# A change to a kernel

A Trainium2 kernel in raw Bass. Each change is traced through the code before it is run; then its result is given, and at the end why.

## The inputs

From the reference program:

~~~python
D_MODEL = 2048
BATCH = 1
SEQ = 256
DEPTH = 1
ATTN_WIDTH = D_MODEL // 2
ATTN_HEAD_DIM = 128
N_ATTN_HEADS = ATTN_WIDTH // ATTN_HEAD_DIM
SSM_WIDTH = D_MODEL - ATTN_WIDTH
SSM_HEAD_DIM = 64
N_SSM_HEADS = SSM_WIDTH // SSM_HEAD_DIM
N_SSM_GROUPS = 2
SSM_HEADS_PER_GROUP = N_SSM_HEADS // N_SSM_GROUPS
D_STATE = 128
SSM_CONV = 4
SSM_CHUNK = 256
SSM_CONV_CH = SSM_WIDTH + 2 * N_SSM_GROUPS * D_STATE
MOBA_BLOCK = 256
MOBA_TOPK = 3
MOBA_Q_CHUNK = 32
REL_BUCKETS = 32
REL_MAX_DIST = 128
FFN_DIM = 5632
FFN_CONV = 3
IN_COLS = 3 * ATTN_WIDTH + 2 * SSM_WIDTH + 2 * N_SSM_GROUPS * D_STATE + N_SSM_HEADS
EPS = 1e-6
GRID_W = 64
MEM_LEN = 256
NA_HEADS = 8
NA_HEAD_DIM = 128
NA_WIDTH = NA_HEADS * NA_HEAD_DIM
NA_ROWS_MAX = 8
NA_COLS = 16
MLA_HEADS = 8
MLA_Q_RANK = 512
MLA_KV_RANK = 256
MLA_NOPE_DIM = 128
MLA_ROPE_DIM = 64
MLA_V_DIM = 128
MLA_QK_DIM = MLA_NOPE_DIM + MLA_ROPE_DIM
MLA_WIDTH = MLA_HEADS * MLA_V_DIM
ROPE_THETA = 10000.0
Q_BLOCK = 128
X_HEADS = 4
def setup_inputs(seed=0):
    out = dict(first_inputs(seed))
    for name, value in second_inputs(seed + 1).items():
        if name != "x":
            out[name + "_2"] = value
    return out
def setup_inputs(seed=0):
    import zlib
    import numpy as np
    out = dict(_drawn_inputs(seed))
    spreads = {}
    factors = {'norm_mix_g': 2.761,
     'conv_ssm_b': 8.0,
     'd_skip': 4.111,
     'ssm_norm_g': 3.47,
     'norm_ffn_g': 3.278,
     'conv_ffn_b': 8.0,
     'ln_mix_2': 2.926,
     'q_norm_2': 8.0,
     'kv_norm_2': 4.916,
     'na_out_norm_2': 5.122,
     'mla_out_norm_2': 5.479,
     'ln_mem_2': 8.0,
     'mem_norm_2': 8.0,
     'ln_ffn_2': 5.037,
     'final_norm_2': 2.789}
    for name, (base, spread) in spreads.items():
        noise = np.random.default_rng([zlib.crc32(name.encode()), seed]).standard_normal(out[name].shape)
        drawn = base * np.exp(spread * noise) if base else spread * noise
        out[name] = __import__('jax').numpy.asarray(drawn.astype(out[name].dtype))
    for name, factor in factors.items():
        out[name] = (out[name] * factor).astype(out[name].dtype)
    return out
~~~

## The kernel

This version passes the check below. Parts that the changes do not touch are left out, as marked.

~~~python
from contextlib import ExitStack
import numpy as np
import concourse.bass as bass
from concourse import mybir
F32 = mybir.dt.float32
F32R = mybir.dt.float32r
I32 = mybir.dt.int32
ALU = mybir.AluOpType
ACT = mybir.ActivationFunctionType
AX_X = mybir.AxisListType.X
P = 128
D = 2048
# ... lines 13 to 21 left out
HD = 128
# ... lines 23 to 28 left out
STREAM = [("xk", 16), ("win", 44), ("dt", 1), ("xv", 16), ("wout", 16), ("up", 88), ("down", 44),
# ... lines 30 to 37 left out
GROUPS = [("xk", 4), ("win", 11), ("dt", 1), ("xv", 4), ("wout", 4), ("up", 22), ("down", 2),
# ... lines 39 to 63 left out
NORMS = [("mem", [(16, D)]), ("mix", [(16, D)]), ("mixin", [(8, 1024), (4, 512), (4, 512)]),
# ... lines 65 to 67 left out
def quads_of(groups):
    out, c = [], 0
    for g, (n, _) in enumerate(groups):
# ... lines 71 to 82 left out
NORM_GROUPS = dict(NORMS)
AL_XO = _a
def al_before(name):
    if name == "xo":
        return AL0["lnffn"]
    return AL0[name] + (4 if name == "lnffn" else 0)
def tmp_at(first):
    return first if first < al_before("lnffn") else first - 4
HEADS = {"moba": 0, "na": 8, "mla": 16, "x": 24}
def block_program(nc, stream, ada, xT, memT, vecs, consts, onehot, relb, rpb, out, rel_dram,
                  rpb_dram, k_dram, v_dram, mh_dram, ml_dram):
    ctx = ExitStack()
    with ctx:
# ... lines 96 to 121 left out
        q_r, k_r = region(0), region(1)
        v_r = arena[:, 4096:6144].rearrange("p (t n) -> p t n", t=2)
# ... lines 124 to 155 left out
        tmp_ready, ah_ready, al_ready = sem("tmp_ready"), sem("ah_ready"), sem("al_ready")
        res_ready = sem("res_ready")
        hid_ready, hs_ready, hl_ready = sem("hid_ready"), sem("hs_ready"), sem("hl_ready")
        silu_ready = sem("silu_ready")
        scr_stored, rel_landed = sem("scr_stored"), sem("rel_landed")
        rel_ps, rel_row = sem("rel_ps"), sem("rel_row")
        rpb_zero, rpb_in = sem("rpb_zero"), sem("rpb_in")
        bias_landed = [sem("bias_landed0"), sem("bias_landed1")]
        spill = [sem("spill0"), sem("spill1")]
        spill_v, reload_done = sem("spill_v"), sem("reload_done")
        mem_stored, mem_back = sem("mem_stored"), sem("mem_back")
        s_ready, max_ready, exp_done, p_ready = (sem("s_ready"), sem("max_ready"),
                                                 sem("exp_done"), sem("p_ready"))
        pt_ready, pt_copied, o_ready, o_evac = (sem("pt_ready"), sem("pt_copied"),
                                                sem("o_ready"), sem("o_evac"))
        c_ready = sem("c_ready")
        dt_exp, dt_done = sem("dt_exp"), sem("dt_done")
        xt_ready, xt_copied, gram_ready, gram_masked = (sem("xt_ready"), sem("xt_copied"),
                                                        sem("gram_ready"), sem("gram_masked"))
        seg_ready, seg_summed, decay_ready, m_ready, y_ready, y_done = (
            sem("seg_ready"), sem("seg_summed"), sem("decay_ready"), sem("m_ready"),
            sem("y_ready"), sem("y_done"))
        rot_ready, rot_done = sem("rot_ready"), sem("rot_done")
        out_ready, s_out = sem("out_ready"), sem("s_out")
        def col(name, i=0, n=1):
            return vec[:, V0[name] + i:V0[name] + i + n]
        def const(name, a=0, b=None):
            width = dict(CONST)[name]
            return con[:, C0[name] + a:C0[name] + (width if b is None else b)]
        def acc(G):
            return ps[:, 2 * (G % 2):2 * (G % 2) + 2, :].rearrange("p b (c t) -> p (b c) t", t=S)
        def acc_tok(G):
            return ps[:, 2 * (G % 2):2 * (G % 2) + 2, :]
        def acc_b(c):
            return ps[:, 4 + 2 * c:6 + 2 * c, :].rearrange("p b (c t) -> p (b c) t", t=S)
        def ada_slot(i):
# ... lines 192 to 197 stand in the diff
            return acc(u)[:, 0:chunks, :]
        def head_state(c):
            return ps[:, 4 + c % 2, 0:S]
        block = ctx.enter_context(nc.Block())
        @block.sync
        def _(sp):
            def stream_tile(t, slot, first=False):
                if not first:
                    sp.wait_ge(lo_ready, t * 2 - 2 * RAW + 2)
                sp.dma_start(raw[:, slot], stream[t]).then_inc(raw_landed[slot], 16)
            def ada_rows(u, pair, first=False, early=False):
                ring = 4 if early else 2
                for i in (2 * pair, 2 * pair + 1):
                    if not (first and i < ring):
                        sp.wait_ge(ada_used, u * 8 + (i + 1 - ring))
                    sp.dma_start(ada_slot(i % ring), ada[u * 8 + i]).then_inc(ada_landed[i % ring], 16)
            for q in range(4):
                sp.dma_start(region(0, 16)[:, 4 * q:4 * q + 4, :], memT[:, 4 * q:4 * q + 4, :])\
                  .then_inc(s_mem[q], 16)
                if q == 1:
                    sp.dma_start(vec[:, :], vecs).then_inc(s_vec, 16)
            for t in range(4):
                stream_tile(t, t, True)
            sp.dma_start(res[:, :, :], xT).then_inc(s_res, 16)
            for u in range(2):
                for pair in range(4):
                    ada_rows(u, pair, u == 0, True)
            with sp.Fori(1, 4) as g:
                for s in range(4):
# ... lines 227 to 239 stand in the diff
            with sp.Fori(0, 4) as g:
                for s in range(4):
                    stream_tile(g * 4 + (77 + s), (77 + s) % 4)
                    ada_rows(g + 20, s)
            turns = (TILES - 93) // 4
            with sp.Fori(0, turns) as g:
                for s in range(4):
                    stream_tile(g * 4 + (93 + s), (93 + s) % 4)
            for t in range(93 + 4 * turns, TILES):
                stream_tile(t, t % 4)
            for q in range(4):
                sp.wait_ge(out_ready, q + 1)
                sp.dma_start(out[:, 4 * q:4 * q + 4, :], res[:, 4 * q:4 * q + 4, :]).then_inc(s_out, 16)
            sp.wait_ge(s_out, 64)
        @block.gpsimd
        def _(pool):
            pool.memset(ones[:, :], 1.0).then_inc(ones_ready, 1)
            def low_part(h, slot, tile_slot, part):
                pool.wait_ge(hi_ready, h + 1)
                pool.tensor_tensor(w_lo[:, slot], raw[:, tile_slot, part * HALF:(part + 1) * HALF],
                                   w_hi[:, slot].bitcast(F32), ALU.subtract).then_inc(lo_ready, 1)
            with pool.Fori(0, TILES // 4) as i:
                for s in range(8):
                    low_part(i * 8 + s, s % 4, s // 2, s % 2)
            for t in range(TILES // 4 * 4, TILES):
                for part in range(2):
                    low_part(2 * t + part, (2 * t + part) % 4, t % 4, part)
        @block.scalar
        def _(act):
            def hi(h, base):
                n = base if h is None else h + base
                tile_slot = (base // 2) % 4
                count = 16 * (base // 8 + 1)
                act.wait_ge(raw_landed[tile_slot], count if h is None else h * 2 + count)
                if h is not None or base >= SLOTS:
# ... lines 275 to 299 left out
            def norm(name, source, ready, halves_before):
                squares(name, source, ready)
                if name not in ("fin", "fin2"):
                    split_high(al_before(name), [(c, n) for _, c, n, _, _ in quads_of(NORM_GROUPS[name])],
# ... lines 304 to 327 left out
            squares("mix", lambda c, n: res[:, c:c + n, :], lambda q: None)
# ... lines 329 to 340 left out
            his(H0["win"], 4)
            group_done(H0["win"])
            spill_group(3, k_dram[3])
            act.wait_ge(mem_stored, 32)
            split_high(al_before("mix"), [(c, n) for _, c, n, _, _ in quads_of(NORM_GROUPS["mix"])],
                       H0["win"])
            his(H0["win"] + 4, 4)
# ... lines 348 to 350 left out
            for g in range(1, 12):
                last = g == 11
                his(H0["win"] + 8 * g, 2 if last else 4)
                group_done(H0["win"] + 8 * g)
                G = G0["win"] + g - 1
# ... lines 356 to 359 left out
                elif g - 1 < 6:
                    j = g - 1 - 4
                    act.copy(v_r[:, :, 512 * j:512 * j + 512], acc_tok(G)).then_inc(evac[G % 2], 1)
# ... lines 363 to 372 left out
                if not last:
                    his(H0["win"] + 8 * g + 4, 4)
# ... lines 375 to 383 left out
            def xv_step(n):
                if n >= 9 and n % 8 == 1:
                    xv_group_out(n // 8 - 1)
                hi(None, H0["xv"] + n + 4)
            def load_bias(u, kind, h):
                slot = bias[:, u % 2, :]
                if kind == "moba":
# ... lines 391 to 402 left out
            def attention(kind, dst, scale, chunks=1, beside=None):
                u0 = HEADS[kind]
                n = XH if kind == "x" else NH
                biased = kind in ("moba", "na")
                def exp(u):
                    act.wait_ge(max_ready, u + 1)
                    src = logit[:, u % 2, :] if biased else ps[:, 4 + u % 2, :]
                    for qt in range(2):
                        ins = act.activation(prob[:, u % 2, qt * S:(qt + 1) * S], src[:, qt * S:(qt + 1) * S],
                                             ACT.Exp, bias=small[:, 4 * (u % 2) + qt:4 * (u % 2) + qt + 1],
                                             scale=1.0 if biased else scale,
                                             accum_out=small[:, 8 + 4 * (u % 2) + qt:9 + 4 * (u % 2) + qt])
                    ins.then_inc(exp_done, 1)
                    if biased and u + 2 < u0 + n:
                        load_bias(u + 2, kind, u + 2 - u0)
                def copies(u):
                    act.wait_ge(pt_ready, u + 1)
                    act.copy(probT[:, u % 2, :], ps[:, 6 + u % 2, :]).then_inc(pt_copied, 1)
                def output(u):
                    act.wait_ge(o_ready, u + 1)
                    h = u - u0
                    act.copy(dst[:, h * chunks:(h + 1) * chunks, :], head_out(u, chunks)).then_inc(o_evac, 1)
                exp(u0)
                for u in range(u0, u0 + n):
                    if u + 1 < u0 + n:
                        exp(u + 1)
                    if beside is not None:
                        beside(2 * (u - u0))
                    copies(u)
                    if beside is not None:
                        beside(2 * (u - u0) + 1)
                    if u > u0:
                        output(u - 1)
                output(u0 + n - 1)
            act.wait_ge(silu_ready, 3)
            load_bias(0, "moba", 0)
            load_bias(1, "moba", 1)
# ... lines 440 to 446 stand in the diff
            for tt in range(2):
                for hf in range(2):
                    act.wait_ge(xt_ready, 2 * tt + hf + 1)
                    act.copy(xtok[:, tt, hf * 512:(hf + 1) * 512], ps[:, 4 + 2 * tt + hf, :]).then_inc(xt_copied, 1)
            for h in range(STATE_HEADS):
                act.wait_ge(seg_summed, h + 1)
# ... lines 453 to 459 stand in the diff
            def mixin_source(c, n):
                return q_r[:, c:c + n, :] if c < 8 else z_r[:, c - 8:c - 8 + n, :]
            def residual_ready(name):
                def wait(q):
                    if name == "fin":
                        act.wait_ge(res_ready, q + 1)
                    elif name in ("down", "down2") and q >= 2:
                        act.wait_ge(evac_b, 2 * (name == "down2") + q - 1)
                    else:
                        G = G0[name] + q
                        act.wait_ge(evac[G % 2], G // 2 + 1)
                return wait
            norm("mixin", mixin_source, mixin_ready, H0["wout"])
            his(H0["wout"] + 4, 4)
            his(H0["wout"] + 8, 24)
            his(H0["up"], 4)
            norm("ffn", lambda c, n: res[:, c:c + n, :], residual_ready("wout"), H0["up"])
            his(H0["up"] + 4, 4)
            def ffn_silu(par, G, i=None):
                act.wait_ge(evac[G % 2], G // 2 + 1 if i is None else i + (G // 2 + 1))
                act.activation(conv[:, par, 0:2, :], conv[:, par, 0:2, :], ACT.Silu).then_inc(silu_ready, 1)
            his(H0["up"] + 8, 4)
            ffn_silu(0, G0["up"])
            his(H0["up"] + 12, 4)
            with act.Fori(0, 10) as i:
                for p in range(2):
                    his(H0["up"] + 16 + 8 * p, 4, h=i * 16)
                    ffn_silu((1 + p) % 2, G0["up"] + 1 + p, i)
                    his(H0["up"] + 20 + 8 * p, 4, h=i * 16)
            his(H0["down"], 2)
            ffn_silu(1, G0["up"] + 21)
            his(H0["down"] + 2, 2)
            def hidden_high(n, quad, base_hs):
                act.copy(a_hi[:, (n % 2) * 4:(n % 2) * 4 + 4, :],
                         hidden[:, bass.ds(quad * 4, 4), :] if not isinstance(quad, int)
                         else hidden[:, 4 * quad:4 * quad + 4, :]).then_inc(hs_ready, 1)
# ... lines 496 to 515 left out
            for g in range(1, 7):
# ... lines 517 to 521 left out
                else:
                    j = g - 1 - 4
                    act.copy(v_r[:, :, 512 * j:512 * j + 512], acc_tok(G)).then_inc(evac[G % 2], 1)
# ... lines 525 to 531 left out
            act.wait_ge(al_ready, al_before("lnmix") + 4)
            load_bias(8, "na", 0)
            load_bias(9, "na", 1)
            attention("na", q_r, HD ** -0.5, beside=win2_step)
# ... lines 536 to 549 left out
            for i, (used, dst) in enumerate(dsts):
# ... lines 551 to 558 left out
                else:
                    if i == 2:
                        act.wait_ge(tmp_ready, tmp_at(al_before("qkv")) + 2)
# ... lines 562 to 564 left out
            act.wait_ge(al_ready, al_before("qkv") + 2)
            attention("mla", qn_r, 192 ** -0.5)
            def mixin2_source(c, n):
                return q_r[:, c:c + n, :] if c < 8 else qn_r[:, c - 8:c - 8 + n, :]
            norm("mixin2", mixin2_source, lambda q: act.wait_ge(o_evac, 16 if q < 2 else 24), H0["wout2"])
            act.wait_ge(al_ready, al_before("mixin2") + 4)
# ... lines 571 to 589 left out
            attention("x", qx_r, 512 ** -0.5, chunks=4)
# ... lines 591 to 607 left out
            with act.Fori(0, 10) as i:
# ... lines 609 to 619 left out
        def _(pe):
# ... lines 621 to 649 left out
            def group(kind, G, h0, al=None, i=None, chunks=4):
                n = G // 2
                pe.wait_ge(evac[G % 2], n if i is None else i + n) if (i is not None or n) else None
                for s in range(8):
                    wait_half(h0 + s + 1 if i is None else i * 16 + (h0 + s + 1))
                    if al is not None and s % 2 == 0:
                        al_quad(al + s // 2 + 1)
                    if kind == "T":
# ... lines 658 to 660 left out
            def groups(kind, name, a, b, al=None):
                G, h = G0[name], H0[name]
                if al is not None:
                    group(kind, G + a, h + 8 * a, al)
                    a += 1
                if (b - a) // 2 >= 2:
                    n = (b - a) // 2
                    with pe.Fori(0, n) as i:
                        group(kind, G + a, h + 8 * a, i=i)
                        group(kind, G + a + 1, h + 8 * a + 8, i=i)
                    a += 2 * n
                for g in range(a, b):
                    group(kind, G + g, h + 8 * g)
            def sums(name):
                for q, (g, _, n, start, stop) in enumerate(quads_of(NORM_GROUPS[name])):
                    k = SQ0[name] + q
                    pe.wait_ge(sq_ready, k + 1)
                    for j in range(n):
                        mm = pe.matmul(ps[:, 4 + g // 2, (g % 2) * S:(g % 2) * S + S], ones[:, :],
                                       sq[:, k % 2, j * S:(j + 1) * S], start=start and j == 0,
                                       stop=stop and j == n - 1, skip_group_check=True)
                    mm.then_inc(sq_used, 1)
            def ada_sum(s):
                pe.wait_ge(ada_used, 32 * (s + 1))
                if s:
                    pe.wait_ge(mod_ready, s)
                for c in range(16):
                    mm = pe.matmul(ps[:, 7, c:c + 1], ada_acc[:, c * P:(c + 1) * P], ones[:, 0:1],
                                   start=True, stop=True, skip_group_check=True)
                mm.then_inc(ada_summed, 1)
            ident = const("ident")
            pe.wait_ge(ones_ready, 1)
            pe.wait_ge(s_const, 16)
            pe.wait_ge(rel_landed, 32)
            pe.matmul(ps[0:8, 5, 0:S], tab_rel, tab_hot[:, 0:S],
                      start=True, stop=True).then_inc(rel_ps, 1)
            sums("mem")
            groups("T", "xk", 0, 1, al=0)
            sums("mix")
            groups("T", "xk", 1, 2)
# ... lines 701 to 712 stand in the diff
            for t in range(2):
                for k in range(16):
                    a = slice(t * P, (t + 1) * P)
                    w = slice(k * 16, (k + 1) * 16)
                    o = acc_tok(G)[:, t, 0:16]
                    pe.matmul(o, a_hi[:, k, a], w_hi[:, h % 4, w], start=k == 0, stop=False,
                              skip_group_check=True)
                    pe.matmul(o, a_lo[:, k, a], w_hi[:, h % 4, w], start=False, stop=False,
                              skip_group_check=True)
# ... lines 722 to 728 stand in the diff
                def scores(u):
                    h = u - u0
                    if u >= 2:
                        pe.wait_ge(exp_done, u - 1)
                    for qt in range(2):
                        o = ps[:, 4 + u % 2, qt * S:(qt + 1) * S]
                        a = slice(qt * P, (qt + 1) * P)
                        for c in range(chunks):
                            mm = pe.matmul(o, q_of(h, c)[:, a], k_of(h, c), start=c == 0,
                                           stop=c == chunks - 1 and rope is None, skip_group_check=True)
                        if rope is not None:
                            lo, qr, kr = rope(h)
                            mm = pe.matmul(o, qr[lo:lo + 64, a], kr[lo:lo + 64, :], start=False, stop=True,
                                           skip_group_check=True)
                    mm.then_inc(s_ready, 1)
                def turn(u):
                    pe.wait_ge(p_ready, u + 1)
                    if u >= 2:
                        pe.wait_ge(pt_copied, u - 1)
                        pe.wait_ge(o_evac, u - 1)
                    for kt in range(2):
                        for qt in range(2):
                            mm = pe.transpose(ps[:, 6 + u % 2, kt * S + qt * P:kt * S + (qt + 1) * P],
                                              prob[:, u % 2, qt * S + kt * P:qt * S + (kt + 1) * P], ident)
                    mm.then_inc(pt_ready, 1)
                def values(u):
                    h = u - u0
                    pe.wait_ge(pt_copied, u + 1)
                    for c in range(chunks):
                        o = head_out(u, chunks)[:, c, :]
                        for kt in range(2):
                            w = slice((h * chunks + c) * P, (h * chunks + c + 1) * P)
                            mm = pe.matmul(o, v[:, kt, w], probT[:, u % 2, kt * S:(kt + 1) * S],
                                           start=kt == 0, stop=kt == 1, skip_group_check=True)
                    mm.then_inc(o_ready, 1)
                scores(u0)
                for u in range(u0, u0 + n):
                    if u + 1 < u0 + n:
                        scores(u + 1)
                    if beside is not None:
                        beside(2 * (u - u0))
                    turn(u)
                    if beside is not None:
                        beside(2 * (u - u0) + 1)
                    if u > u0:
                        values(u - 1)
                values(u0 + n - 1)
            for g in range(4, 6):
                G = G0["win"] + g
                pe.wait_ge(evac[G % 2], G // 2 + 1)
            def xv_half(n):
                G, s = G0["xv"] + n // 8, n % 8
                if s == 0:
                    pe.wait_ge(evac[G % 2], G // 2)
                if n == 0:
# ... lines 784 to 790 stand in the diff
            for t in range(2):
                for hf in range(2):
                    for c in range(4):
                        mm = pe.transpose(ps[:, 4 + 2 * t + hf, c * P:(c + 1) * P],
                                          xs_r[:, 4 * hf + c, t * P:(t + 1) * P], ident)
                    mm.then_inc(xt_ready, 1)
            pe.wait_ge(xt_copied, 2)
            for g in range(2):
                pe.matmul(ps[:, 4 + g, 0:S], bc_r[:, g, 0:P], bc_r[:, 2 + g, :], start=True, stop=True,
                          skip_group_check=True)
                pe.matmul(ps[:, 4 + g, S:S + P], bc_r[:, g, P:S], bc_r[:, 2 + g, P:S], start=True,
                          stop=True, skip_group_check=True).then_inc(gram_ready, 1)
            tri, after = const("tri"), const("after")
            def segment(h):
                pe.wait_ge(seg_ready, h + 1)
                if h >= 2:
                    pe.wait_ge(decay_ready, h - 1)
                else:
                    pe.wait_ge(xt_copied, 3 + h)
                o = ps[:, 6 + h % 2, :]
                r = seg_in[:, h % 2, :]
                pe.matmul(o[:, 0:S], after, r[:, 0:S], start=True, stop=False, skip_group_check=True)
                pe.matmul(o[:, P:S], ones[:, :], r[:, S:S + P], start=False, stop=True,
                          skip_group_check=True)
                pe.matmul(o[:, S:S + P], after, r[:, S:S + P], start=True, stop=True,
                          skip_group_check=True).then_inc(seg_summed, 1)
            def state_out(h):
                pe.wait_ge(m_ready, h + 1)
                c, lo = h // 2, 64 * (h % 2)
                if h == 0:
                    pe.wait_ge(xt_copied, 4)
                if h % 2 == 0 and c >= 2:
                    pe.wait_ge(y_done, c - 1)
                o = head_state(c)[lo:lo + 64, :]
                w = slice(h * 64, (h + 1) * 64)
                m = mix_m[:, h % 2, :]
                pe.matmul(o, xtok[:, 0, w], m[:, 0:S], start=True, stop=False, skip_group_check=True)
                pe.matmul(o[:, P:S], xtok[:, 1, w], m[:, S:S + P], start=False, stop=True,
                          skip_group_check=True).then_inc(y_ready, 1)
            segment(0)
# ... lines 831 to 837 stand in the diff
            groups("T", "wout", 0, 4, al=al_before("mixin"))
            ada_sum(5)
            sums("ffn")
            groups("T", "up", 0, 22, al=al_before("ffn"))
            def down(name, hs0):
                G, base = G0[name], H0[name]
                outs = [[acc(G), acc(G + 1)], [acc_b(0), acc_b(1)]]
                sets = [G % 2, (G + 1) % 2]
                def step(half, n, i, first, last):
                    par = n % 2
                    base_n = base + 4 * n
                    pe.wait_ge(hl_ready, hs0 + n + 1 if i is None else i * 2 + (hs0 + n + 1))
                    for s in range(4):
                        cg, kp = s // 2, s % 2
                        if first and kp == 0 and half == 0:
                            pe.wait_ge(evac[sets[cg]], (G + cg) // 2)
                        wait_half(base_n + s + 1 if i is None else i * 8 + (base_n + s + 1))
                        half_T((base_n + s) % 4, outs[half][cg], par * 4 + 2 * kp, first and kp == 0,
                               last and kp == 1)
                for half in range(2):
                    n0 = 11 * half
                    step(half, n0, None, True, False)
                    with pe.Fori(0, 5) as i:
                        step(half, n0 + 1, i, False, False)
                        step(half, n0 + 2, i, False, False)
            down("down", 0)
            pe.wait_ge(evac_b, 2)
            sums("fin")
            sums("lnmix")
            groups("T", "win2", 0, 4, al=al_before("lnmix"))
            groups("N", "win2", 4, 6)
            def win2_half(n):
                g, s = 6 + n // 8, n % 8
                G = G0["win2"] + g
                if s == 0:
                    pe.wait_ge(evac[G % 2], G // 2)
# ... lines 874 to 878 left out
            attention("na", lambda h, c: q_r[:, h, :], lambda h, c: k_r[:, h, :], v_r, beside=win2_half)
            pe.wait_ge(exp_done, 16)
            sums("qkv")
            a0, lat = al_before("qkv"), H0["uq"]
# ... lines 883 to 909 left out
            attention("mla", lambda h, c: qn_r[:, h, :], lambda h, c: kn_r[:, h, :], v2_r,
# ... lines 911 to 913 left out
            groups("T", "wout2", 0, 4, al=al_before("mixin2"))
            sums("lnmem")
            groups("T", "xq", 0, 4, al=al_before("lnmem"))
# ... lines 917 to 920 left out
            attention("x", lambda h, c: qx_r[:, 4 * h + c, :], lambda h, c: kx_r[:, 4 * h + c, :], vx_r,
                      chunks=4)
            pe.wait_ge(o_evac, 28)
            groups("T", "xo", 0, 4, al=al_before("xo"))
            sums("lnffn")
            groups("T", "gu", 0, 22, al=al_before("lnffn"))
# ... lines 927 to 930 left out
        def _(dve):
# ... lines 932 to 939 left out
            def ada_unit(u):
                s, k4 = u // 4, u % 4
                if k4 == 0 and s:
                    dve.wait_ge(ada_summed, s)
                for i in range(8):
                    n = 8 * u + i
                    ring = 4 if n < ADA_EARLY else 2
                    turn = n // 4 if n < ADA_EARLY else (ADA_EARLY // 4 + (n - ADA_EARLY) // 2)
                    dve.wait_ge(ada_landed[i % ring], 16 * (turn + 1))
                    k, part = 4 * k4 + i // 2, i % 2
                    a = ada_acc[:, part * 1024:(part + 1) * 1024]
                    ck = small[:, 16 + k:17 + k]
                    if k == 0:
                        ins = dve.tensor_scalar(a, ada_slot(i % ring), ck, None, ALU.mult)
                    else:
                        dve.wait_ge(ada_used, n - 1)
                        ins = dve.scalar_tensor_tensor(out=a, in0=ada_slot(i % ring), scalar=ck, in1=a,
                                                       op0=ALU.mult, op1=ALU.add)
                    ins.then_inc(ada_used, 1)
            def ada_mod(s):
                dve.wait_ge(ada_summed, s + 1)
                sl = ADA_ORDER[s]
                dve.tensor_tensor(mod[:, s, :], ps[:, 7, 0:16], col("b_ada", 16 * sl, 16), ALU.add)\
                   .then_inc(mod_ready, 1)
                dve.wait_ge(mod_ready, s + 1)
                if sl in (1, 4):
                    g = col("mix_g" if sl == 1 else "ffn_g", 0, 16)
                    link(dve.scalar_tensor_tensor(out=mod[:, s, :], in0=mod[:, s, :], scalar=1.0, in1=g,
                                                  op0=ALU.add, op1=ALU.mult))
                    settle()
            def newton(name):
                groups = NORM_GROUPS[name]
                dve.wait_ge(sq_used, SQ0[name] + len(quads_of(groups)))
                w = len(groups) * S
                v, u, y = work[:, 0:w], work[:, 768:768 + w], rstd[:, 0:w]
                for g, (_, width) in enumerate(groups):
# ... lines 976 to 994 left out
            def norm(name, source, gain, shift=None, summed=False):
                if not summed:
                    newton(name)
                first = al_before(name)
# ... lines 999 to 1075 left out
            def conv_ssm(g, j, par):
                G = G0["win"] + g
                dve.wait_ge(half_used, H0["win"] + 8 * g + 8)
                if j == 2:
                    dve.wait_ge(silu_ready, 1)
                convolve(conv[:, par], acc(G), lambda c, t: col("cs_w", 4 * (4 * j + c) + t),
                         lambda c: col("cs_b", 4 * j + c), 4, evac[G % 2])
            def attention(kind, scale):
                u0 = HEADS[kind]
                n = XH if kind == "x" else NH
                biased = kind in ("moba", "na")
                def front(u):
                    dve.wait_ge(s_ready, u + 1)
                    src = ps[:, 4 + u % 2, :]
                    neg = small[:, 4 * (u % 2):4 * (u % 2) + 2]
                    if biased:
                        landed = 32 * (u // 2 + 1) if kind == "moba" else 128 + 64 * ((u - u0) // 2 + 1)
                        dve.wait_ge(bias_landed[u % 2], landed)
                        b = bias[:, u % 2, :]
                        if kind == "na":
                            b3 = b.rearrange("p (r c) -> p r c", c=GRID)
                            link(dve.tensor_tensor(b3, b3, const("window").unsqueeze(1).broadcast_to([P, 8, GRID]),
                                                   ALU.add))
                            settle()
                        link(dve.scalar_tensor_tensor(out=logit[:, u % 2, :], in0=src, scalar=scale, in1=b,
                                                      op0=ALU.mult, op1=ALU.add))
                        settle()
                        src = logit[:, u % 2, :]
                    ins = dve.tensor_reduce(neg, src.rearrange("p (q k) -> p q k", q=2), AX_X, ALU.max,
                                            negate=True)
                    if not biased:
                        link(ins)
                        settle()
                        ins = dve.tensor_scalar(neg, neg, scale, None, ALU.mult)
                    ins.then_inc(max_ready, 1)
                def back(u):
                    dve.wait_ge(exp_done, u + 1)
                    r = small[:, 32 + 2 * (u % 2):34 + 2 * (u % 2)]
                    link(dve.reciprocal(r, small[:, 8 + 4 * (u % 2):10 + 4 * (u % 2)]))
                    settle()
                    for qt in range(2):
                        o = prob[:, u % 2, qt * S:(qt + 1) * S]
                        ins = dve.tensor_scalar(o, o, r[:, qt:qt + 1], None, ALU.mult)
                    ins.then_inc(p_ready, 1)
                front(u0)
                for u in range(u0, u0 + n):
                    if u + 1 < u0 + n:
                        front(u + 1)
                    back(u)
            dve.memset(tab_rpb, 0.0).then_inc(rpb_zero, 1)
            link(dve.memset(tab_row[:, S:REL], MASKED))
            dve.wait_ge(rel_ps, 1)
            settle()
            dve.tensor_copy(tab_row[:, 0:S], ps[0:8, 5, 0:S]).then_inc(rel_row, 1)
            dve.wait_ge(s_vec, 16)
            for q in range(4):
                dve.wait_ge(s_mem[q], 16)
            memory = region(0, 16)
            norm("mem", lambda c: memory[:, c, :], lambda c: col("mem_g", c))
            dve.wait_ge(al_ready, 4)
            newton("mix")
            dve.wait_ge(c_ready, 1)
            for u in range(8):
                if u == 4:
                    ada_mod(0)
                ada_unit(u)
            ada_mod(1)
# ... lines 1143 to 1159 stand in the diff
                ins = dve.tensor_tensor(dts[:, 0, 16 * t:16 * t + 16], acc_tok(G)[:, t, 0:16],
                                        col("dtb", 0, 16), ALU.add)
            ins.then_inc(evac[G % 2], 1)
            dve.wait_ge(evac[G % 2], G // 2 + 1)
            dve.scalar_tensor_tensor(out=dts[:, 1, :], in0=dts[:, 0, :], scalar=-1.0, in1=dts[:, 0, :],
                                     op0=ALU.mult, op1=ALU.min).then_inc(dt_done, 1)
            attention("moba", HD ** -0.5)
            e, s_, z2, p_ = dts[:, 2, :], dts[:, 6, :], dts[:, 7, :], dts[:, 8, :]
            dve.wait_ge(dt_exp, 1)
            link(dve.tensor_scalar(dts[:, 4, :], e, 2.0, None, ALU.add))
            link(dve.tensor_scalar(dts[:, 9, :], dts[:, 0, :], 0.0, None, ALU.max))
            settle()
            link(dve.reciprocal(dts[:, 5, :], dts[:, 4, :]))
            settle()
            link(dve.tensor_tensor(s_, e, dts[:, 5, :], ALU.mult))
            settle()
            link(dve.tensor_tensor(z2, s_, s_, ALU.mult))
            settle()
            link(dve.tensor_scalar(p_, z2, 1.0 / 15, None, ALU.mult))
            for k in (13, 11, 9, 7, 5, 3):
                settle()
                link(dve.scalar_tensor_tensor(out=p_, in0=p_, scalar=1.0 / k, in1=z2, op0=ALU.add,
                                              op1=ALU.mult))
            settle()
            link(dve.scalar_tensor_tensor(out=p_, in0=p_, scalar=1.0, in1=s_, op0=ALU.add, op1=ALU.mult))
            settle()
            link(dve.scalar_tensor_tensor(out=dts[:, 10, :], in0=p_, scalar=2.0, in1=dts[:, 9, :],
                                          op0=ALU.mult, op1=ALU.add))
            settle()
            for t in range(2):
                link(dve.scalar_tensor_tensor(out=dts[:, 11, 16 * t:16 * t + 16],
                                              in0=dts[:, 10, 16 * t:16 * t + 16], scalar=-1.0,
                                              in1=dts[:, 3, 0:16], op0=ALU.mult, op1=ALU.mult))
            settle()
            tri = const("tri")
            dve.wait_ge(gram_ready, 2)
# ... lines 1196 to 1232 left out
            norm("mixin", lambda c: q_r[:, c, :] if c < 8 else z_r[:, c - 8, :],
                 lambda c: col("attn_g", c) if c < 8 else col("ssm_g", c - 8))
            residual_groups("wout", gate=2, between=lambda g: ada_unit(20 + g))
            ada_mod(5)
# ... lines 1237 to 1259 left out
            with dve.Fori(0, 10) as i:
# ... lines 1261 to 1271 left out
            attention("na", HD ** -0.5)
# ... lines 1273 to 1287 left out
            attention("mla", 192 ** -0.5)
            dve.wait_ge(o_evac, 24)
            norm("mixin2", lambda c: q_r[:, c, :] if c < 8 else qn_r[:, c - 8, :],
# ... lines 1291 to 1296 left out
            attention("x", 512 ** -0.5)
            for q in range(4):
                dve.wait_ge(ah_ready, al_before("xo") + q + 1)
# ... lines 1300 to 1314 left out
            with dve.Fori(0, 10) as i:
# ... lines 1316 to 1331 left out
def _cols(v, width=P):
    return np.asarray(v).reshape(-1, width).T
# ... lines 1334 to 1336 left out
    after = (p[:, None] > p[None, :]).astype(np.float32)
# ... lines 1338 to 1359 left out
def _layout(a):
# ... lines 1361 to 1396 left out
    turned = lambda x: x[0].T.reshape(16, P, S).transpose(1, 0, 2)
# ... lines 1398 to 1401 left out
def kernel(**inputs):
# ... lines 1403 to 1416 left out
    return got.transpose(1, 0, 2).reshape(D, S).T.reshape(1, S, D)
~~~

## The check

Each version is built for the chip and then run in the instruction-level simulator with its race detector on. The run must end, and the outputs must be finite and agree with the reference within bounds. A version can fail by a data race, a semaphore race, a deadlock, NaN or inf, wrong values, a read of memory that it has not written, or a refusal by the build. The simulator fills memory that was never written with NaN and refuses most reads of bytes that still belong to an earlier tile.

## Change 1, to the kernel above

~~~diff
--- before.py
+++ after.py
@@ -192,6 +192,8 @@
             if i < 2:
                 return ada_ring[:, i]
             return arena[:, 8192 + 1024 * (i - 2):8192 + 1024 * (i - 1)]
+        def xv_halves(h):
+            return (12 + 2 * h, 13 + 2 * h) if h < 4 else (16 + h,)
         def head_out(u, chunks):
             if chunks == 1:
                 return ps[:, 6 + u % 2:7 + u % 2, 0:S]
@@ -227,13 +229,15 @@
                     stream_tile(g * 4 + s, s)
                     for pair in range(2):
                         ada_rows(g * 2 + s // 2, 2 * (s % 2) + pair, early=True)
-            with sp.Fori(4, 15) as g:
+            for s in range(4):
+                stream_tile(16 + s, s)
+                for pair in range(2):
+                    ada_rows(8 + s // 2, 2 * (s % 2) + pair)
+            with sp.Fori(5, 15) as g:
                 for s in range(4):
                     stream_tile(g * 4 + s, s)
-                    ada_rows(g + 4, s)
+                    ada_rows(g + 5, s)
             stream_tile(60, 0)
-            for pair in range(4):
-                ada_rows(19, pair)
             with sp.Fori(0, 4) as g:
                 for s in range(4):
                     stream_tile(g * 4 + (61 + s), (61 + s) % 4)
@@ -440,7 +444,7 @@
             act.wait_ge(half_used, H0["xv"])
             act.dma_start(a_hi[:, :, :].bitcast(F32), mh_dram).then_inc(mem_back, 16)
             act.dma_start(a_lo[:, :, :].bitcast(F32), ml_dram).then_inc(mem_back, 16)
-            attention("moba", q_r, HD ** -0.5, beside=xv_step)
+            attention("moba", q_r, HD ** -0.5, beside=lambda i: xv_step(i - 4) if i >= 4 else None)
             act.wait_ge(dt_done, 1)
             act.activation(dts[:, 2, :], dts[:, 1, :], ACT.Exp)
             act.activation(dts[:, 3, 0:16], col("alog", 0, 16), ACT.Exp).then_inc(dt_exp, 1)
@@ -453,7 +457,8 @@
                 if h >= 2:
                     act.wait_ge(m_ready, h - 1)
                 act.activation(decay[:, h % 2, :], ps[:, 6 + h % 2, 0:384], ACT.Exp).then_inc(decay_ready, 1)
-                xv_step(16 + h)
+                for n in xv_halves(h):
+                    xv_step(n)
             xv_group_out(3)
             def mixin_ready(q):
                 act.wait_ge(y_done, 8)
@@ -701,12 +706,14 @@
             ada_sum(0)
             groups("T", "xk", 2, 4)
             ada_sum(1)
-            groups("T", "win", 0, 4, al=al_before("mix"))
+            groups("T", "win", 0, 3, al=al_before("mix"))
             ada_sum(2)
+            groups("T", "win", 3, 4)
             groups("N", "win", 4, 6)
-            groups("T", "win", 6, 8)
+            groups("T", "win", 6, 7)
             ada_sum(3)
-            groups("T", "win", 8, 11)
+            groups("T", "win", 7, 11)
+            ada_sum(4)
             G, h = G0["dt"], H0["dt"]
             pe.wait_ge(evac[G % 2], G // 2)
             wait_half(h + 2)
@@ -722,7 +729,6 @@
                     mm = pe.matmul(o, a_hi[:, k, a], w_lo[:, h % 4, w], start=False, stop=k == 15,
                                    skip_group_check=True)
             mm.then_inc(half_used, 2)
-            ada_sum(4)
             def attention(kind, q_of, k_of, v, chunks=1, rope=None, beside=None):
                 u0 = HEADS[kind]
                 n = XH if kind == "x" else NH
@@ -784,7 +790,8 @@
                     pe.wait_ge(mem_back, 32)
                 wait_half(H0["xv"] + n + 1)
                 half_N((H0["xv"] + n) % 4, acc_tok(G), 2 * s, s == 0, s == 7)
-            attention("moba", lambda h, c: q_r[:, h, :], lambda h, c: k_r[:, h, :], v_r, beside=xv_half)
+            attention("moba", lambda h, c: q_r[:, h, :], lambda h, c: k_r[:, h, :], v_r,
+                      beside=lambda i: xv_half(i - 4) if i >= 4 else None)
             pe.wait_ge(silu_ready, 3)
             pe.wait_ge(exp_done, 8)
             pe.wait_ge(o_evac, 8)
@@ -831,7 +838,8 @@
             for h in range(STATE_HEADS):
                 if h + 1 < STATE_HEADS:
                     segment(h + 1)
-                xv_half(16 + h)
+                for n in xv_halves(h):
+                    xv_half(n)
                 state_out(h)
             sums("mixin")
             pe.wait_ge(y_done, 8)
@@ -1143,17 +1151,17 @@
             dve.wait_ge(s_const, 16)
             norm("mix", lambda c: res[:, c, :], lambda c: mod[:, 0, c:c + 1], lambda c: mod[:, 1, c:c + 1],
                  summed=True)
-            for g in range(12):
+            ada_unit(8)
+            for g in range(11):
                 if g == 7:
                     conv_ssm(6, 0, 0)
                 if g == 8:
                     conv_ssm(7, 1, 1)
-                if g == 11:
-                    conv_ssm(10, 2, 0)
-                if g in (4, 8):
-                    ada_mod(g // 4 + 1)
-                ada_unit(8 + g)
+                if g in (3, 7):
+                    ada_mod((g + 5) // 4)
+                ada_unit(9 + g)
             ada_mod(4)
+            conv_ssm(10, 2, 0)
             G = G0["dt"]
             dve.wait_ge(half_used, H0["dt"] + 2)
             for t in range(2):
~~~

### Trace

**Step 1. The diff, hunk by hunk.**
- Helper `xv_halves(h)`: two halves for h < 4, one after that.
- SP: tiles 16 to 19 now carry ada units 8 and 9, two row pairs per tile, ring 2. `Fori(5, 15)` carries unit g + 5. The separate load of unit 19 after tile 60 is gone. This touches `raw_landed`, `ada_landed` and `ada_used`.
- ACT: moba's `beside` starts at i = 4, so 12 xv steps run there. The state loop runs `xv_halves(h)`.
- PE: `ada_sum(2)`, `(3)` and `(4)` move to after win groups 2, 6 and 10; they use PSUM bank 7, `ada_summed` and `mod_ready`. The xv halves are rescheduled like ACT's.
- DVE: `ada_unit(8)` runs right after `norm("mix")`, then units 9 to 19. The mods come at g = 3 and 7, and `conv_ssm(10, 2, 0)` follows `ada_mod(4)`.

**Step 2. Numbering.** `STREAM` begins xk 16, win 44, dt 1. Tiles are therefore xk 0–15, win 16–59, dt 60, xv from 61, which agrees with `stream_tile(60, 0)`. A tile is two halves, so `H0["win"]` = 32. Halves 32 and 33 are tile 16; halves 34 and 35 are tile 17.

**Step 3. SP coverage of ada units.** Before: units 0–7 early, 8–18 in `Fori(4, 15)`, then 19. After: 8 and 9 in the straight part, where s//2 gives 8, 8, 9, 9 and the pairs are 0,1 / 2,3 / 0,1 / 2,3. Then g = 5 gives unit 10 and g = 14 gives 19. Units 20–23 follow at `g + 20`. No unit is missed or doubled, so coverage holds.

**Step 4. DVE order of units and mods.** Unit 8 comes first, then g = 0..2 gives 9, 10, 11. At g = 3 comes `ada_mod(2)`, then unit 12. At g = 7 come `conv_ssm(6)`, `ada_mod(3)` and unit 16; g = 10 gives unit 19, then `ada_mod(4)`. PE's `ada_sum(2)` waits for `ada_used` 96 = units 0–11, which are complete before DVE stops at `ada_summed` 3. `ada_sum(3)` waits for 128 = units 0–15, complete at g = 6. `ada_sum(4)` waits for 160 = unit 19. Each sum precedes its mod without a circle among these counters.

**Step 5. What SP waits for at the new straight part.** The wait is `sp.wait_ge(ada_used, u * 8 + (i + 1 - ring))` with ring 2. By the end of unit 7, `ada_used` is 64.
- s = 0: `stream_tile(16, 0)` waits for `lo_ready` 2·16 − 8 + 2 = 26 (with RAW = 4, as four raw slots imply), which is met by the xk tiles.
- Unit 8 pair 0: i = 0 waits for 63, i = 1 waits for 64. Both are met after unit 7.
- Unit 8 pair 1: i = 2 waits for 65. That is the first increment of DVE's unit 8.
- Only after that does s = 1 issue `stream_tile(17, 1)`.

In the old loop at g = 4, tile 16 was followed by pair 0 alone, then tile 17, then pair 1. The wait for 65 stood behind tile 17; now it stands in front of it.

**Step 6. When does DVE reach 65?** `ada_used` is incremented only in `ada_unit`. The order on DVE is units 0–7, `ada_mod(1)`, `dve.wait_ge(s_const, 16)`, `norm("mix", ..., summed=True)`, then `ada_unit(8)`. So 65 needs the whole of `norm("mix")` to be passed by the DVE queue.

**Step 7. Does anything before that need tile 17?** On ACT the printed order is `his(H0["win"], 4)`, `group_done(H0["win"])`, `spill_group(3, k_dram[3])`, `act.wait_ge(mem_stored, 32)`, then `split_high(al_before("mix"), ...)`. `his` of four covers halves 32–35. For base 34, `tile_slot` = 17 % 4 = 1 and count = 16 · (34 // 8 + 1) = 80. Slot 1 receives tiles 1, 5, 9, 13 and 17, so 80 is exactly the fifth landing, tile 17. With four landings the semaphore stands at 64. ACT stops at half 34, in front of the mix split.

**Step 8. Does DVE's `norm("mix")` need ACT's split?** The bodies of `split_high` and of DVE's `norm` are left out. The printed roles are: `hs_ready` is incremented by ACT's `hidden_high` copy into `a_hi`; `ah_ready`, `al_ready` and `tmp_ready` stand for the high copy, the low remainder and the staged value. DVE waits for `ah_ready` at `al_before("xo") + q + 1` before further work, and waits for `al_ready` 4 after `norm("mem")`. PE's first win group waits for `al_before("mix") + 1` onward. A low part is the value minus its rounded high copy, as `low_part` does for weights, so forming `a_lo` needs `a_hi`, which ACT's split supplies. On that reading DVE cannot finish the mix norm while ACT is held at half 34. The dependence rests on these names and waits rather than on a printed body.

**Step 9. The circle.** SP holds tile 17 behind `ada_used` 65. DVE holds 65 behind `norm("mix")`. `norm("mix")` holds for ACT's `split_high`. ACT holds for tile 17 in slot 1. Could another queue load tile 17? `raw` is filled only by `stream_tile` on SP. Could units 0–7 give a 65th count? Eight units give 64. Could the ring be 4? The new call omits `early`, and ring 4 would make i = 2 wait for 63, but the code passes no such flag. Nothing printed breaks the circle, and timing has no part in it.

**Step 10. Later streaming.** Conv 6 follows unit 15, whose rows now travel with tiles 40–43; before, it followed unit 14 on the same tiles. The same shift holds for conv 7 with tiles 44–47. Conv 10 follows unit 19 with tiles 56–59 and `ada_mod(4)`, which needs PE past win 10. PE's dt group is G = 15 and waits for the parity of win 9, not for conv 10. No second circle appears in the printed part.

**Step 11. xv schedule.** Moba gives n = 0..11, h = 0..3 gives 12..19 and h = 4..15 gives 20..31, 32 halves on both engines in the same order. Group outputs occur at ACT steps 9, 17 and 25; PE half 16, in h = 2, needs group 0's, issued at step 9. This matches.

**Step 12. Bank 7.** `ada_sum(4)` now precedes dt, whose output goes to the `acc` banks 0–3. DVE reads bank 7 in `ada_mod(4)` before the moba `back` calls that release PE's `turn(1)` into that bank. Ordered through `p_ready`.

**Step 13. Weighing.** The circle of step 9 is met on every schedule, early in the run and before any altered result could be compared. The expected outcome is a hang, with SP at `ada_used` ≥ 65 and ACT at `raw_landed[1]` ≥ 80. The remaining doubt is the unprinted norm body.

Verdict before the run: it deadlocks (chance of passing: 6 in 100).

### Result

The version deadlocked.

~~~text
DeadlockException: Deadlock detected!
simulate(): machine quiescent with 50 timeline(s) still parked — deadlock:
  core 0 I-15968: parked on SemWait { wait: SyncWait { sync_type: semaphore, id: 130, ant_name: Some("ah_ready"), wait_mode: sem_ge_imm, wait_value: Some(5), wait_reg: None }, receive_overhead_ns: 7 }
  core 0 I-296: parked on SemWait { wait: SyncWait { sync_type: semaphore, id: 122, ant_name: Some("ada_used"), wait_mode: sem_ge_imm, wait_value: Some(65), wait_reg: None }, receive_overhead_ns: 0 }
  core 0 I-4323: parked on SemWait { wait: SyncWait { sync_type: semaphore, id: 131, ant_name: Some("al_ready"), wait_mode: sem_ge_imm, wait_value: Some(5), wait_reg: None }, receive_overhead_ns: 29 }
[cut]
~~~

## Trying a fix

Steps 5 to 9 found this. `ada_used` 65 is SP's wait for unit 8's third row, now ahead of tile 17; `ah_ready` 5 and `al_ready` 5 are `mix`'s first quad. The cut list omits ACT's `raw_landed[1]`. The repair tried here issues tile 17 before that row.

~~~diff
--- before.py
+++ after.py
@@ -232,6 +232,7 @@
             for s in range(4):
                 stream_tile(16 + s, s)
-                for pair in range(2):
-                    ada_rows(8 + s // 2, 2 * (s % 2) + pair)
+                ada_rows(8, s)
+            for pair in range(4):
+                ada_rows(9, pair)
             with sp.Fori(5, 15) as g:
                 for s in range(4):
~~~

Tiles 16 to 19 again carry unit 8 in the passing version's order, so tile 17 precedes the wait for 65. Unit 9 follows tile 19; its highest wait is 78, which DVE reaches in units 8 and 9 with no wait for tile 20. Row order and counts stay. The risk is a second fault, so far hidden by the early hang, in the moved sums, `conv_ssm(10, 2, 0)` or the xv schedule; the printed waits show none. Chance of passing: 85 in 100.

The patched version passed the check.

The pass confirms that issuing tile 17 ahead of the wait for 65 removes the hang; the patched version was not run on a chip. The patch cures the fault and keeps all later shifts. It gives up two pairs per tile on tiles 16 to 19, and all of unit 9 now stands between tiles 19 and 20. Issuing tile 17 before unit 8's pair 1 and keeping the rest would be another place to mend; it was not run. No moved sum or xv hunk was tested alone.

## Why change 1 failed

The rule comes from the code: an in-order queue stops at an unmet wait, so a load issued behind a wait must not be one that the wait's producer needs before it can reach the awaited count. Before the change, one pair per tile kept unit 8's third row behind tile 17, which protected ACT's half 34. A chip would hang too, since the Trainium skill's page on debugging hangs lists an unsatisfiable set of semaphore waits as a cause (not run).

The trace in hindsight. The verdict was right. Steps 5 and 7 decided it: 65 stands in front of tile 17, and half 34 needs 16 · 5 = 80 on slot 1. Step 8 rested on left-out bodies of `split_high` and DVE's `norm`. The printed wait at `ah_ready` 5, one above the four mem quads, supports that reading. Step 13's "ACT at `raw_landed[1]` ≥ 80" follows from the code but is not in the printed message. The moved ada sums, the xv schedule and bank 7 in steps 4 and 10 to 12 stand unchanged in the patched version, whose pass shows no fault in them together in the simulator.

To carry over. When loads of two streams are interleaved anew on one in-order queue, compute each ring wait's value and check that its producer can reach that value without depending, directly or through the other engines, on a load issued later on that same queue.
